# A change to a kernel

A Trainium2 kernel in Tile for eight cores. Each change is traced through the code before it is run; then its result is given, and at the end why.

## The inputs

From the reference program:

~~~python
D_MODEL = 1024
BATCH = 1
SEQ = 1024
DEPTH = 2
GRID_W = 64
CTX_LEN = 256
HEAD_DIM = 64
NA_HEADS = 6
NA_DIM = NA_HEADS * HEAD_DIM
NA_ROWS = 8
NA_COLS = 16
NA_QBLOCK = 16
NA_KSPAN = 32
HG_HEADS = 6
HG_DK = 64
HG_DV = 64
HG_DIM = HG_HEADS * HG_DV
HG_CHUNK = 64
CONV_DIM = 256
CONV_WIDTH = 3
MIX_DIM = NA_DIM + HG_DIM + CONV_DIM
N_EXPERTS = 16
EXPERT_DIM = 512
EC_CAPACITY_FACTOR = 2
ROPE_BASE = 10000.0
NORM_EPS = 1e-6
N_MOD = 6
kernel_name = 'hybrid_na_hgrn2_shortconv_ecmoe_dit'
_drawn_inputs = setup_float32
def setup_float32(seed: int = 0) -> dict:
    key = jax.random.key(0)
    ks = jax.random.split(key, 20)
    nrm = jax.random.normal
    d = D_MODEL
    in_cols = sum(_in_sizes())
    return {
        'x': nrm(ks[0], (BATCH, SEQ, d), jnp.float32),
        'c': nrm(ks[1], (BATCH, d), jnp.float32),
        'ctx': nrm(ks[2], (BATCH, CTX_LEN, d), jnp.float32),
        'c_ctx': nrm(ks[3], (d,), jnp.float32),
        'w_mod': nrm(ks[4], (DEPTH, d, N_MOD * d), jnp.float32) * (0.5 * d ** -0.5),
        'b_mod': 0.02 * nrm(ks[5], (DEPTH, N_MOD * d), jnp.float32),
        'norm1_w': 1.0 + 0.1 * nrm(ks[6], (DEPTH, d), jnp.float32),
        'w_in': nrm(ks[7], (DEPTH, d, in_cols), jnp.float32) * d ** -0.5,
        'na_q_norm': 1.0 + 0.1 * nrm(ks[8], (DEPTH, HEAD_DIM), jnp.float32),
        'na_k_norm': 1.0 + 0.1 * nrm(ks[9], (DEPTH, HEAD_DIM), jnp.float32),
        'na_rpb': 0.5 * nrm(ks[10], (DEPTH, NA_HEADS, 2 * NA_ROWS - 1, 2 * NA_COLS - 1), jnp.float32),
        'hg_lb_logits': nrm(ks[11], (2, DEPTH, HG_HEADS * HG_DK), jnp.float32),
        'hg_norm': 1.0 + 0.1 * nrm(ks[12], (DEPTH, HG_DV), jnp.float32),
        'conv_w': nrm(ks[13], (DEPTH, CONV_WIDTH, CONV_DIM), jnp.float32) * CONV_WIDTH ** -0.5,
        'w_out': nrm(ks[14], (DEPTH, MIX_DIM, d), jnp.float32) * MIX_DIM ** -0.5,
        'norm2_w': 1.0 + 0.1 * nrm(ks[15], (DEPTH, d), jnp.float32),
        'w_router': nrm(ks[16], (DEPTH, d, N_EXPERTS), jnp.float32) * d ** -0.5,
        'w_exp_gate': nrm(ks[17], (DEPTH, N_EXPERTS, d, EXPERT_DIM), jnp.float32) * d ** -0.5,
        'w_exp_up': nrm(ks[18], (DEPTH, N_EXPERTS, d, EXPERT_DIM), jnp.float32) * d ** -0.5,
        'w_exp_down': nrm(ks[19], (DEPTH, N_EXPERTS, EXPERT_DIM, d), jnp.float32) * EXPERT_DIM ** -0.5,
    }
def setup_float32(seed=0):
    import zlib
    import numpy as np
    out = dict(_drawn_inputs(seed))
    spreads = {}
    factors = {'ctx': 2.939, 'na_q_norm': 8.0, 'na_k_norm': 8.0, 'na_rpb': 6.267, 'hg_norm': 3.305}
    for name, (base, spread) in spreads.items():
        noise = np.random.default_rng([zlib.crc32(name.encode()), seed]).standard_normal(out[name].shape)
        drawn = base * np.exp(spread * noise) if base else spread * noise
        out[name] = jnp.asarray(drawn.astype(out[name].dtype))
    for name, factor in factors.items():
        out[name] = (out[name] * factor).astype(out[name].dtype)
    return out
def setup_inputs():
    return {k: jnp.asarray(v).astype(jnp.bfloat16) for k, v in setup_float32(0).items()}
~~~

## The kernel

This version passes the check below. Parts that the changes do not touch are left out, as marked.

~~~python
import numpy as np
# ... lines 2 to 7 stand in the diff
ALU = mybir.AluOpType
AX = mybir.AxisListType
G8 = [list(range(8))]
T, C, TC = 128, 32, 160
RB = 4
RSPLIT = 3
NEG = -1e30
FMIN = float(np.exp(-9.0))
def input_shard_spec():
    a = ("core_a", "core_b", "hbm")
    return {
        "x": (None, a, None),
        "ctx": (None, a, None),
        "w_mod": (None, None, a),
        "b_mod": (None, a),
        "w_exp_gate": (None, a, None, None),
        "w_exp_up": (None, a, None, None),
        "w_exp_down": (None, a, None, None),
    }
def _tables():
    t = {}
    eye = np.eye(128, dtype=np.float32)
    rot = np.zeros((128, 128), np.float32)
    for m in range(128):
        hb, i = divmod(m, 64)
        blk, j = divmod(i, 16)
        src = hb * 64 + (blk ^ 1) * 16 + j
        rot[src, m] = -1.0 if blk % 2 == 0 else 1.0
    bones = np.kron(np.eye(2), np.ones((64, 64))).astype(np.float32) / 64.0
    mk = np.zeros((128, 2, 128), np.float32)
    s = np.arange(128)
    same = (s[:, None] // 32) == (s[None, :] // 32)
    mk[:, 0] = same & (s[:, None] <= s[None, :])
    mk[:, 1] = same & (s[:, None] >= s[None, :])
    iota = np.tile(np.arange(128, dtype=np.float32), (128, 1))
    thr = np.where(s[None, :] < s[:, None], -1e-37, 0.0).astype(np.float32)
    sel = (s[:, None] % 32 == np.arange(32)[None, :]).astype(np.float32)
    flip = 8.0 * np.kron(np.eye(2), np.eye(64)[::-1]).astype(np.float32)
    t["cbf"] = np.concatenate([eye, bones, mk.reshape(128, -1), flip, sel], axis=1).astype(ml_dtypes.bfloat16)
    t["cb2"] = np.concatenate([iota, thr], axis=1).astype(ml_dtypes.bfloat16)
    cnt = np.tile(128.0 * (7 - np.arange(8, dtype=np.float32)), (128, 1))
    t["cf"] = np.concatenate([eye, rot, cnt], axis=1)
    inv = 10000.0 ** (-np.arange(16, dtype=np.float32) / 16.0)
    pc = np.zeros((8, 128, 320 + 192), np.float32)
    nam = np.full((8, 128, 10, 64), NEG, np.float32)
    for c in range(8):
        tok = np.arange(c * 128, c * 128 + 128)
        ar = (tok // 64).astype(np.float32)[:, None] * inv
        ac = (tok % 64).astype(np.float32)[:, None] * inv
        ang = np.concatenate([ar, ar, ac, ac], axis=-1).astype(np.float32)
        cs, sn = np.cos(ang).T, np.sin(ang).T
        pc[c, :, 0:128] = np.concatenate([cs, cs], 0)
        pc[c, :, 128:160] = 1.0
        pc[c, :, 160:288] = np.concatenate([sn, sn], 0)
        sm = np.zeros((2, 6, 16), np.float32)
        sm[0, 0:3, 0:8] = 1
        sm[0, 0:3, 8:8 + c] = 1
        sm[0, 3:6, 8:16] = 1
        sm[0, 3:6, c + 1:8] = 1
        sm[1, 0:3, 0:c] = 1
        sm[1, 3:6, 8 + c + 1:16] = 1
        pc[c, :, 320:] = sm.reshape(1, -1)
        kb = min(max(c - 2, 0), 3)
        for q in range(128):
            r, col = 2 * c + q // 64, q % 64
            rs = min(max(r - 4, 0), 8)
            w0 = min(max(col - 8, 0), 48)
            for j in range(10):
                if rs <= 2 * kb + j < rs + 8:
                    nam[c, q, j, w0:w0 + 16] = 0
    t["pc"] = pc
    t["nam"] = nam.reshape(8, 128, 640).astype(ml_dtypes.bfloat16)
    return t
def kernel(tc, ins, outs):
    nc = tc.nc
    V, S, Gp, PE = nc.vector, nc.scalar, nc.gpsimd, nc.tensor
    tabs = {k: nc.inline_tensor(v, name="tab_" + k) for k, v in _tables().items()}
    pid = nc.partition_id()
    kb = (0xFE40 >> (pid * 2)) % 4
    def exch(items):
        with tc.collective(replica_groups=G8, shared_outs=[it[0] for it in items], sems=len(items)) as cc:
            incs = []
            for sem, (o, i, kind, pat) in zip(cc.sems, items):
                incs.append(cc.remote_dma_broadcast_einops(o, i, remote_sem=sem, **{kind: pat}))
            for sem, inc, it in zip(cc.sems, incs, items):
                cc.wait_inc(sem, inc, acquire=[it[0]])
    from contextlib import ExitStack
    es = ExitStack()
    with es:
# ... lines 97 to 130 left out
        x_c = cp.tile([32, 1024], F32, name="x_c")
# ... lines 132 to 154 left out
        rel1 = (0x02444468 >> (pid * 4)) % 16
# ... lines 156 to 160 left out
        def rstd_(out, in_, scale):
            V.tensor_scalar(out, in_, scale, 1e-6, ALU.mult, ALU.add)
            return Gp.tensor_tensor(out, out, nhalf[0:out.shape[0]].to_broadcast(list(out.shape)), ALU.pow)
# ... lines 164 to 179 left out
        def load_win(l, gate=None, i0=0, i1=10, out=None):
            v_ = ins["w_in"][l].rearrange("(p k) n -> p k n", k=8)
            out = {} if out is None else out
            for i, ci in list(enumerate(WORD))[i0:i1]:
# ... lines 184 to 188 left out
        def adaln(l, wms, bm, mm):
# ... lines 190 to 195 left out
            exch([(modd[l][:].rearrange("a (r n) -> a r n", r=8), mm, "repeat", "R a n -> S a R n")])
        ET = mybir.EngineType
# ... lines 198 to 205 left out
        ss0 = cp.tile([128, 2], F32, name="ss0")
        bm0, mm0 = xbs[0:2, 2, 0:768], xn2[0:2, 1, 0:768]
        with ExitStack() as stk:
            cc0 = stk.enter_context(tc.collective(replica_groups=G8, shared_outs=[modd[0][:].rearrange("a (r n) -> a r n", r=8)], sems=1))
            stk.enter_context(tc.manual_schedule(engines={ET.SP, ET.Activation, ET.DVE, ET.Pool, ET.PE}))
# ... lines 211 to 221 left out
            for n, nm in enumerate(("norm1_w", "norm2_w")):
# ... lines 223 to 233 left out
            for n, nm in enumerate(("na_q_norm", "na_k_norm")):
# ... lines 235 to 246 left out
            V.tensor_copy(x_c[:], xcb)
            S.activation(xn0[:], x_l[:], AF.Square, accum_out=ss0[:, 0:1])
            S.activation(xn0c, x_c[:], AF.Square, accum_out=ss0[0:32, 1:2])
            rstd_(ss0[:, 0:1], ss0[:, 0:1], 1.0 / 1024)
            rstd_(ss0[0:32, 1:2], ss0[0:32, 1:2], 1.0 / 1024)
# ... lines 252 to 255 left out
            V.tensor_scalar(xn0[:], x_l[:], ss0[:, 0:1], None, ALU.mult)
            V.tensor_scalar(xn0c, x_c[:], ss0[0:32, 1:2], None, ALU.mult)
            V.tensor_tensor(mm0.rearrange("p (h f) -> p h f", h=2), pm[0:2].rearrange("p (h f) -> p h f", h=2)[:, :, 0:384], bm0.rearrange("p (h f) -> p h f", h=2), ALU.add)
            (sem,) = cc0.sems
            mo_ = modd[0][:].rearrange("a (r n) -> a r n", r=8)
            cc0.wait_inc(sem, cc0.remote_dma_broadcast_einops(mo_, mm0, remote_sem=sem, repeat="R a n -> S a R n"), acquire=[mo_])
            load_mc(0, nc.sync)
            nc.sync.dma_start(out=cbf[:], in_=tabs["cbf"][:])
            nc.sync.dma_start(out=pcs[:], in_=tabs["pc"][bass.ds(pid, 1)].rearrange("a p f -> (a p) f"))
# ... lines 265 to 284 left out
        for l in range(2):
# ... lines 286 to 300 left out
            def router_bp():
# ... lines 302 to 304 left out
                S.activation(brow[:, 0:nv], plb[:, 0:16 * nv].rearrange("p (v e) -> p v e", v=nv), AF.Copy, scale=-2.0)
            def router_x(v, np_, xt, xnb, xT):
                for kk in range(2):
# ... lines 308 to 314 left out
                    else:
                        S.activation(dst, src, AF.Copy)
                        S.activation(xnb[:], xt[:], AF.Square, accum_out=rst2[0:np_, v:v + 1])
                return rstd_(rst2[0:np_, v:v + 1], rst2[0:np_, v:v + 1], 1.0 / 1024)
            def router_l(v, np_, xt, xnb, af, xT):
# ... lines 320 to 326 left out
                S.activation(af[:], af[:], AF.Exp, bias=mxr[0:np_, 0:1], accum_out=mxr[0:np_, 1:2])
# ... lines 328 to 342 left out
            with tc.sbuf_pool(name="ap%d" % l, bufs=1, reuse_waits="tile") as ap:
# ... lines 344 to 364 left out
                manual = tc.manual_schedule(engines={ET.SP, ET.Activation, ET.DVE, ET.Pool, ET.PE})
# ... lines 366 to 373 left out
                attn = tc.collective(replica_groups=G8, shared_outs=[laall[:].rearrange("p r d g -> p r (d g)"), kall[:], kct[:], vcd[:], vall[:], kvall[0][:].rearrange("p r d v -> p r (d v)"), kvall[1][:].rearrange("p r d v -> p r (d v)"), zrcv[:]] + ([] if last else [mo1]), sems=8 if last else 9)
                with ExitStack() as stk:
                    cc = stk.enter_context(attn)
                    stk.enter_context(manual)
                    sems = list(cc.sems)
                    def exch_(items):
                        for o, i, kind, pat in items:
                            sem = sems.pop(0)
                            inc = cc.remote_dma_broadcast_einops(o, i, remote_sem=sem, **{kind: pat})
                            cc.wait_inc(sem, inc, acquire=[o])
                    hT = ap.tile([128, 8, 160], BF, name="hT", tag="hT")
                    layer_params()
                    if l == 0:
                        nc.sync.dma_start(out=nam[:], in_=tabs["nam"][bass.ds(pid, 1)].rearrange("a p f -> (a p) f"))
# ... lines 388 to 437 left out
                    def qk_proj(n, ci):
                        p = b1()
                        pfeat(ci, p)
                        S.activation(qkf[:, 2 * n], p[:, 0:480], AF.Copy)
                        S.activation(sq[:, 480 * n:480 * n + 480], p[:, 0:480], AF.Square)
# ... lines 443 to 491 left out
                    S.activation(v_l[:], pl[:, 0:384], AF.Copy)
                    S.activation(v_c[:], pc_[0:32, 0:384], AF.Copy)
                    exch_([
                        (laall[:].rearrange("p r d g -> p r (d g)"), lam[:].rearrange("p d g -> p (d g)"), "repeat", "R p f -> S p R f"),
                        (kall[:], qkT[:, 3:6, 0:128], "repeat", "R p b t -> S p b (R t)"),
                        (kct[:], qkT[:, 3:6, 128:160], "repeat", "R p b t -> S p b (R t)"),
                        (vcd[:], v_c[:], "repeat", "R p f -> S (R p) f"),
                        (vall[:], v_l[:], "repeat", "R p f -> S p R f"),
# ... lines 500 to 502 left out
                    S.activation(i_l[:], pl[:, 0:384], AF.Copy)
                    S.activation(i_c[:], pc_[0:32, 0:384], AF.Copy)
# ... lines 505 to 513 left out
                    S.activation(kc[:], ptc[0:32], AF.Copy)
# ... lines 515 to 517 left out
                    for g_, (kx, ix) in enumerate(((kl, i_l), (kc, i_c))):
# ... lines 519 to 523 left out
                    S.activation(summ[:, 1].rearrange("p d v -> p (d v)"), pkc[:, 512:896], AF.Copy)
                    exch_([
                        (kvall[0][:].rearrange("p r d v -> p r (d v)"), summ[:, 0].rearrange("p d v -> p (d v)"), "repeat", "R p f -> S p R f"),
                        (kvall[1][:].rearrange("p r d v -> p r (d v)"), summ[:, 1].rearrange("p d v -> p (d v)"), "repeat", "R p f -> S p R f"),
# ... lines 528 to 530 left out
                    S.activation(ee[:, 480:960], xi[:, 480:960], AF.Copy)
                    ph = b1()
                    pfeat(3, ph)
                    S.activation(hq[:], ph[:, 0:480], AF.Copy, scale=0.125)
# ... lines 535 to 626 left out
                    def na_r(h):
# ... lines 628 to 632 left out
                        S.activation(pb[:], sp[:, 0:896], AF.Exp, scale=0.125, bias=nm[:], accum_out=sums[:, h:h + 1])
                        pbs[h] = pb
                    pts = {}
                    def na_t(h, on_v):
# ... lines 637 to 643 left out
                        else:
                            S.activation(pt[:], ptp[:], AF.Copy)
# ... lines 646 to 655 left out
                    def ctx_s():
# ... lines 657 to 670 left out
                        for g_ in range(2):
                            S.activation(pb[:, g_], sp[:, 256 * g_:256 * g_ + 256], AF.Exp, scale=0.125, bias=nm[:, g_:g_ + 1], accum_out=sm[:, g_:g_ + 1])
# ... lines 673 to 738 left out
                    S.activation(u_s[:].rearrange("p b t -> p (b t)"), cps[1][:, 160:480], AF.Copy)
                    S.activation(bg[:].rearrange("p b t -> p (b t)"), cps[0][:, 0:320], AF.Copy)
# ... lines 741 to 747 left out
                    for i, col in enumerate((1, 128, 131, 162)):
                        V.tensor_copy(zs[:, :, i], zp[:, :, col])
                    exch_([(zrcv[:], zs[:].rearrange("p b i -> p (b i)"), "repeat", "R p f -> S p R f")])
# ... lines 751 to 815 left out
                    S.activation(klb[:], ptl[:], AF.Copy)
                    na_t(3, False)
                    na_a(5)
                    for d2 in range(3):
# ... lines 820 to 824 left out
                        S.activation(kv[:, 2 * d2:2 * d2 + 2].rearrange("p d c v -> p (d c v)"), pkv[:], AF.Copy)
# ... lines 826 to 870 left out
                    V.tensor_copy(zsel[:], zed[:, bass.ds(pid, 3)].rearrange("p r (b i) -> p r b i", b=2))
                    for i, (col, sl_, e_) in enumerate(((0, 0, 1), (129, 2, 0), (130, 0, 3), (163, 2, 2))):
# ... lines 873 to 883 left out
                    def gla_stats(np_, p):
# ... lines 885 to 887 left out
                        for hh in range(2):
                            S.activation(yv[:, hh], p[hh][0:np_, 0:192].rearrange("p (h v) -> p h v", h=3), AF.Square)
                        ms = ap.tile([128, 6], F32, name="ms", tag="ms", bufs=2)
                        V.tensor_reduce(ms[0:np_], y2, AX.X, ALU.add)
                        rstd_(ms[0:np_], ms[0:np_], 1.0 / 64)
# ... lines 893 to 917 left out
                    if not last:
                        sc_c = ap.tile([128, 6, 64], BF, name="sc1", tag="vct")
                        S.activation(sc_c[:].rearrange("p d v -> p (d v)"), pst1[:, 0:384], AF.Copy)
                    sc_l = ap.tile([128, 6, 64], BF, name="sc0", tag="v_l")
                    S.activation(sc_l[:].rearrange("p d v -> p (d v)"), pst[:, 0:384], AF.Copy)
# ... lines 923 to 942 left out
                    S.activation(mixT[:, 0:3], ptm[:, 0:3, 0:128], AF.Copy)
# ... lines 944 to 950 left out
                    S.activation(mixT[:, 3], ptm[:, 3, 0:128], AF.Copy)
# ... lines 952 to 970 left out
                    if not last:
                        exch_([(mo1, mm_, "repeat", "R a n -> S a R n")])
# ... lines 973 to 978 left out
                    if not last:
# ... lines 980 to 983 left out
                        S.activation(mixTc[:, 0:6], ptm2[:], AF.Copy)
                tc.hold_ready_signals(G8, hold.ins)
            with tc.sbuf_pool(name="ep%d" % l, bufs=1, reuse_waits="tile") as ap:
# ... lines 987 to 996 left out
                with ExitStack() as stk:
                    cc = stk.enter_context(tc.collective(replica_groups=G8, shared_outs=souts, sems=len(souts)))
                    stk.enter_context(tc.manual_schedule(engines={ET.SP, ET.Activation, ET.DVE, ET.Pool, ET.PE}))
                    sems = list(cc.sems)
                    def exch_(o, i, kind, pat):
                        sem = sems.pop(0)
                        inc = cc.remote_dma_broadcast_einops(o, i, remote_sem=sem, **{kind: pat})
                        cc.wait_inc(sem, inc, acquire=[o])
                    exch_(aw0[:], af0[:].rearrange("p (s e) -> p s e", s=8), "rearrange", "R p S e -> S p R e")
                    exch_(xall[:], xnb0[:], "repeat", "R p f -> S p R f")
# ... lines 1007 to 1033 left out
                    def rank_j(row, aw, rk, e, j, nj, lt, on_pool=False):
                        col = aw[:, j, e:e + 1]
                        jd = ap.tile([128, 128], BF, name="jd", tag="jd", bufs=2)
                        V.scalar_tensor_tensor(jd[:], row[:, 128 * j:128 * j + 128], col, thr, ALU.subtract, ALU.is_gt, accum_out=rk[:, 0, e, j:j + 1])
                        if j < nj - 1:
                            m_, o_ = 128 * (nj - 1 - j), loff(nj, j)
                            lj = lt[:, e, o_:o_ + m_]
                            if not on_pool:
                                V.tensor_scalar(lj, row[:, 128 * j + 128:nj * 128], col, 0.0, ALU.is_le, ALU.add, accum_out=rk[:, 1, e, j:j + 1])
                            else:
                                js = ap.tile([128, 512], BF, name="js", tag="js", bufs=2)
                                S.activation(js[:, 0:m_], lj, AF.Copy, accum_out=rk[:, 1, e, j:j + 1])
# ... lines 1046 to 1060 left out
                    if not last:
                        xct = ap.tile([32, 1024], F32, name="xct", tag="xcall")
                        def ctx_out(i):
# ... lines 1064 to 1067 left out
                            S.activation(xct[:, n0:n1], po2[0:32, 0:n1 - n0], AF.Copy)
# ... lines 1069 to 1097 left out
                    S.activation(rs16[:, 0, 0:512], prw[0][0][:], AF.Copy)
                    V.tensor_copy(rs16[:, 0, 512:1024], prw[0][1][:])
                    for hf in (1, 0):
                        S.activation(rs16[:, 1, 512 * hf:512 * hf + 512], prw[1][0][:, 512 * hf:512 * hf + 512], AF.Copy)
# ... lines 1102 to 1115 left out
                    if not last:
                        for eng, xs in ((Gp, slice(0, 512)), (V, slice(512, 1024))):
                            eng.tensor_tensor(xct[:, xs], xct[:, xs], grc[:, xs], ALU.mult)
                            eng.tensor_tensor(x_c[:, xs], x_c[:, xs], xct[:, xs], ALU.add)
                    rank_p(1, 3)
                    rank_oh(0, 8, rk0, prk0, oh0, 128)
                    if not last:
# ... lines 1123 to 1125 left out
                        router_x(1, 32, x_c, xnb1, xT1)
# ... lines 1127 to 1130 left out
                    if not last:
                        router_l(1, 32, x_c, xnb1, af1, xT1)
                        exch_(acd[:], af1[:].rearrange("p (s e) -> p s e", s=8), "rearrange", "R p S e -> S (R p) e")
                        exch_(xcd[:], xnb1[:], "repeat", "R p f -> S (R p) f")
# ... lines 1135 to 1150 left out
                    if not last:
# ... lines 1152 to 1160 left out
                        S.activation(rsc[:], prc[:], AF.Copy)
# ... lines 1162 to 1191 left out
                    def slot_major(v, e, nj, oh, cap):
# ... lines 1193 to 1199 left out
                        else:
                            S.activation(gts[v][0:cap, e], pg[0:cap], AF.Copy)
# ... lines 1202 to 1217 left out
                    def ffn_up(e):
                        for f2 in range(2):
                            pgu = b2()
                            for i, w in enumerate(ex[e]):
# ... lines 1222 to 1231 left out
                    def ffn_down(e):
                        for v, cap in reversed(vs):
                            ye = ap.tile([128, 1024], BF, name="ye%d_%d" % (v, e))
                            for hf in range(2):
# ... lines 1236 to 1239 left out
                                    V.tensor_scalar(ye[0:cap, 512 * hf:512 * hf + 512], py[0:cap, 0:512], vl[v][0:cap, e:e + 1], None, ALU.mult)
                                else:
                                    S.activation(ye[0:cap, 512 * hf:512 * hf + 512], py[0:cap, 0:512], AF.Copy, scale=vl[v][0:cap, e:e + 1])
                            ys[v].append(ye)
                    ffn_up(0)
                    gate_vals(0, 8, oh0, 128)
                    if not last:
                        vl[1] = ap.tile([128, 2], F32, name="vl1")
                        gate_vals(1, 2, oh1, 32)
                    ffn_up(1)
                    slot_major(0, 0, 8, oh0, 128)
                    if not last:
                        slot_major(1, 0, 2, oh1, 32)
                    ffn_down(0)
                    slot_major(0, 1, 8, oh0, 128)
                    if not last:
                        slot_major(1, 1, 2, oh1, 32)
                    ffn_down(1)
                    if not last:
                        late_params()
                NQ, QW = 4, 256
                yrcv = ap.tile([128, NQ, 8, QW], BF, name="yrcv", tag="big")
                ysnd = ap.tile([128, 8, 1024], BF, name="ysnd", tag="ysnd")
                souts = [yrcv[:, q] for q in range(NQ)]
                if not last:
                    ycs = ap.tile([128, 2, 1024], BF, name="ycs", tag="xcall")
                    ycd = nc.dram_tensor("ycd%d" % l, [256, 1024], BF)
                    ycg = nc.dram_tensor("ycg%d" % l, [256, 1024], BF)
                    ycr = ap.tile([128, 2, 1024], BF, name="ycr", tag="wd")
                    souts.append(ycg[:])
                else:
                    xf = ap.tile([128, NQ, 8, QW], BF, name="xf", tag="wd")
                    souts += [xf[:, q] for q in range(NQ)]
                with ExitStack() as stk:
                    cc = stk.enter_context(tc.collective(replica_groups=G8, shared_outs=souts, sems=len(souts)))
                    stk.enter_context(tc.manual_schedule(engines={ET.SP, ET.Activation, ET.DVE, ET.Pool, ET.PE}))
                    sems = list(cc.sems)
                    halves = [slice(0, 512), slice(512, 1024)]
                    quarts = [slice(QW * q, QW * q + QW) for q in range(NQ)]
                    if not last:
                        for j in range(2):
                            for hf, hs in enumerate(halves):
                                py = b1()
                                for e in range(2):
                                    PE.matmul(py[:], lhsT=gts[1][0:32, e, j], rhs=ys[1][e][0:32, hs], start=(e == 0), stop=(e == 1))
                                if hf:
                                    V.tensor_copy(ycs[:, j, hs], py[:])
                                else:
                                    S.activation(ycs[:, j, hs], py[:], AF.Copy)
                        nc.sync.dma_start(out=ycd[:].rearrange("(j p) f -> p j f", p=128), in_=ycs[:])
                    for q, qs in enumerate(quarts):
                        for j2 in range(4):
                            py = b1()
                            for jj in range(2):
                                for e in range(2):
                                    PE.matmul(py[:, QW * jj:QW * jj + QW], lhsT=gts[0][:, e, 2 * j2 + jj], rhs=ys[0][e][:, qs], start=(e == 0), stop=(e == 1), skip_group_check=True)
                            dst, src = ysnd[:, 2 * j2:2 * j2 + 2, qs], py[:].rearrange("p (j f) -> p j f", j=2)
                            if j2 % 2:
                                V.tensor_copy(dst, src)
                            else:
                                S.activation(dst, src, AF.Copy)
                        if q == 1 and not last:
                            exch_(ycg[:], ycd[:], "rearrange", "R (S p) f -> S (R p) f")
                            nc.sync.dma_start(out=ycr[:], in_=ycg[:].rearrange("(j p) f -> p j f", p=128))
                        exch_(yrcv[:, q], ysnd[:, :, qs], "rearrange", "R p S f -> S p R f")
                    def combine(np_, lhsT, srcs, gt, cs):
                        n = cs.stop - cs.start
                        pr_ = b1()
                        for i, src in enumerate(srcs):
                            PE.matmul(pr_[0:np_, 0:n], lhsT=lhsT, rhs=src, start=(i == 0), stop=(i == len(srcs) - 1))
                        tm = ap.tile([128, 512], F32, name="tm", tag="tm", bufs=2)
                        V.tensor_tensor(tm[0:np_, 0:n], pr_[0:np_, 0:n], gt[0:np_, cs], ALU.mult)
                        return tm[0:np_, 0:n]
                    if last:
                        xo = ap.tile([128, 1024], BF, name="xo")
                    else:
                        xn1 = xp.tile([128, 1024], F32, name="xn1", tag="wu0")
                        xn1c = xp.tile([32, 1024], F32, name="xn1c", tag="wu1")
                        ssq = cp.tile([128, NQ], F32, name="ssq")
                    def ctx_combine():
# ... lines 1320 to 1345 stand in the diff
~~~

## The check

Each version is built for the chip and then run in the instruction-level simulator with its race detector on. The run must end, and the outputs must be finite and agree with the reference within bounds. A version can fail by a data race, a semaphore race, a deadlock, NaN or inf, wrong values, a read of memory that it has not written, or a refusal by the build. The simulator fills memory that was never written with NaN and refuses most reads of bytes that still belong to an earlier tile. Tile gives a tile its slot at its first write; tiles of one tag take their slots in the order in which the code first writes them, while other ready work may be reordered; a deadlock over slots is found when the kernel is built. The race detector takes semaphore waits and drains, with what follows from them, as order. Queue order serves between TensorE's matmuls and transposes, except in the row-tile case below; on another engine it does not order a compute instruction's write after an earlier compute instruction's read, whatever the distance. It also counts as data races, when nothing orders them, two engines on one PSUM bank and 32-partition quadrant, reads included; two matmuls from different row tiles of one tiling mode into one bank and quadrant; and two Pool instructions in which different Q7 cores both read or both write the same 16 partitions, the cores being counted from each operand's start partition. A wait on an engine's compute instruction covers its earlier compute instructions. Most reads of SBUF or PSUM bytes last written under another tensor's name are refused, padding included.

## Change 1, to the kernel above

~~~diff
--- before.py
+++ after.py
@@ -2,6 +2,8 @@
 import ml_dtypes
 import concourse.bass as bass
 from concourse import mybir
+from concourse.libnrt import PhysicalAddress
+from concourse.replica_groups import get_dma_mask_from_physical, logical_to_physical_core_id
 BF = mybir.dt.bfloat16
 F32 = mybir.dt.float32
 AF = mybir.ActivationFunctionType
@@ -1320,26 +1322,38 @@
                         for hs in halves:
                             tm = combine(32, stack, [ycr[:, i, hs] for i in range(2)], grc, hs)
                             V.tensor_tensor(x_c[:, hs], x_c[:, hs], tm, ALU.add)
-                        S.activation(xn1c[:], x_c[:], AF.Square, accum_out=ss0[0:32, 1:2])
-                        rstd_(ss0[0:32, 1:2], ss0[0:32, 1:2], 1.0 / 1024)
-                        V.tensor_scalar(xn1c[:], x_c[:], ss0[0:32, 1:2], None, ALU.mult)
                     for q, qs in enumerate(quarts):
                         if q == 3 and not last:
                             ctx_combine()
                         tm = combine(128, identb, [yrcv[:, q, r] for r in range(8)], gr, qs)
                         if last:
                             V.tensor_tensor(xo[:, qs], x_l[:, qs], tm, ALU.add)
-                            exch_(xf[:, q], xo[:, qs], "repeat", "R p f -> S p R f")
+                            S.activation(xf[:, q, 0], xo[:, qs], AF.Copy)
                         else:
                             V.tensor_tensor(x_l[:, qs], x_l[:, qs], tm, ALU.add)
                             S.activation(xn1[:, qs], x_l[:, qs], AF.Square, accum_out=ssq[:, q:q + 1])
                     if not last:
+                        S.activation(xn1c[:], x_c[:], AF.Square, accum_out=ss0[0:32, 1:2])
                         V.tensor_reduce(ss0[:, 0:1], ssq[:], AX.X, ALU.add)
                         rstd_(ss0[:, 0:1], ss0[:, 0:1], 1.0 / 1024)
                         V.tensor_scalar(xn1[:], x_l[:], ss0[:, 0:1], None, ALU.mult)
+                        rstd_(ss0[0:32, 1:2], ss0[0:32, 1:2], 1.0 / 1024)
+                        V.tensor_scalar(xn1c[:], x_c[:], ss0[0:32, 1:2], None, ALU.mult)
                         xn0, xn0c = xn1, xn1c
                     if not last:
                         load_win(1, None, RB, 10, wins[1])
+                    if last:
+                        for arm in tc.SwitchCoreId([ET.Pool]):
+                            me = arm.logical % 8
+                            at_ = [logical_to_physical_core_id(arm.logical - me + r, arm.node_id_4) for r in range(8)]
+                            mask = [get_dma_mask_from_physical(p, at_[0]) for p in at_]
+                            root = PhysicalAddress.from_phys(at_[0], node_id=arm.node_id_4)
+                            for q, qs in enumerate(quarts):
+                                if me:
+                                    cc.remote_dma(xf[:, q, me], xo[:, qs], remote_sem=sems[q], pid=root.pnc, routing_id=root.rid, dma_engine_mask=mask[me])
+                                else:
+                                    cc.wait_inc(sems[q], sum(m.bit_count() for m in mask[1:]), acquire=[xf[:, q]])
                 if last:
+                  with tc.If(pid == 0):
                     for q, qs in enumerate(quarts):
                         nc.sync.dma_start(out=outs[0][0].rearrange("(r p) f -> p r f", p=128)[:, :, qs], in_=xf[:, q])
~~~

### Trace

1. Hunks in the diff's order.
 - Imports: `PhysicalAddress`, `get_dma_mask_from_physical`, `logical_to_physical_core_id`.
 - `ctx_combine`: the square, `rstd_` and scale of `x_c` leave it. They touch `xn1c` (tag `wu1`) and `ss0[0:32, 1:2]`.
 - Last layer, quarter loop: the broadcast `exch_(xf[:, q], xo[:, qs], ...)` becomes `S.activation(xf[:, q, 0], xo[:, qs], AF.Copy)`.
 - Layer 0, after the loop: the three moved lines are placed around the `ss0[:, 0:1]` chain.
 - Last layer: a per-core switch on Pool, with `cc.remote_dma` on seven cores and `cc.wait_inc` on one, over `sems[q]`.
 - Output: the four stores now sit under `tc.If(pid == 0)`.

2. Are the imported names shadowed or mistyped? In the printed lines each is used only in the switch: two as calls, and `PhysicalAddress.from_phys` once. The `if last:` / two-space `with` / deeper `for` nesting is legal Python. Whether the library provides these names is not printed.

3. The moved context norm. `ctx_combine()` still runs at `q == 3`, with two trips over `halves`. Each trip does `V.tensor_tensor(x_c[:, hs], x_c[:, hs], tm, ALU.add)`, so after it all 1024 columns of `x_c` are new.
 - The square `S.activation(xn1c[:], x_c[:], AF.Square, accum_out=ss0[0:32, 1:2])` now follows the whole quarter loop, so it reads the finished `x_c`. The cross-engine dependency from VectorE to ScalarE is a tracked one.
 - `xn1c` takes its `wu1` slot later, at this square. `xn1` has `wu0`, first written at q=0. The tags differ, so their relative order does not matter, and the square still precedes `load_win`, as before.

4. Queue orders after the move, layer 0.
 - ScalarE: four `xn1` squares, then the `xn1c` square.
 - VectorE: reduce into `ss0[:, 0:1]`, in-place scaling inside `rstd_`, `xn1` scale, in-place scaling of `ss0[0:32, 1:2]`, `xn1c` scale.
 - Pool: power on column 0, then power on column 1.

 Can these wait in a circle? VectorE's `xn1` scale waits for Pool's first power, which waits for VectorE's earlier `tensor_scalar`. VectorE's second `tensor_scalar` waits only for ScalarE's square. Pool's second power waits for that. Every edge goes to an earlier item, so there is no cycle.

 Do the columns clash? Column 0 and column 1 of `ss0` are separate bytes. The `xn1c` scale reads column 1 after Pool wrote it, across engines, hence with a semaphore. `xn0, xn0c = xn1, xn1c` comes after both writes. Values are unchanged.

5. Which semaphores does `sems[q]` name? In the last layer `souts` has `yrcv` quarters 0..3 and then `xf` quarters 0..3: eight outs, `sems=len(souts)` = 8, and `sems = list(cc.sems)`. `exch_` does `sems.pop(0)` and its closure reads the rebound `sems` and `cc`. The four `yrcv` calls pop entries 0..3; the `ycg` call is guarded by `not last`. Four entries remain, originals 4..7, matching the `xf` quarters. The removed broadcast used to pop them; indexing now leaves them in the list. So `sems[0]` is the semaphore for `xf[:, 0]` and `sems[3]` that for `xf[:, 3]`. No `yrcv` semaphore is reused.

6. Does the wait match the increments? On core 0, `me` = 0 and every q takes the else branch: `wait_inc(sems[q], sum(m.bit_count() for m in mask[1:]), ...)`. Cores 1..7 each issue one `remote_dma` per q to `root` with `dma_engine_mask=mask[me]`.
 - The mask list is computed in each arm from the same `at_` list against the same `at_[0]`, so the receiver's entries 1..7 are the senders' own masks.
 - The Trainium skill says a DMA's participating engines each post an increment, and that only the full count means the data landed. The printed threshold counts one per selected engine, summed over seven senders. No proper subset of senders reaches the total if each engine posts one.
 - Whether `remote_dma` posts exactly one per mask bit is in the builder and not printed. The count is at least consistent in form.

 Can different increments meet one wait? Only the full sum satisfies it, each quarter has its own semaphore, and each is used once. On cores 1..7 nothing waits on these semaphores and nothing raises them.

7. Is every byte of `xf` on core 0 written before the store? For q=0, row 0 comes from core 0's ScalarE copy and rows 1..7 from senders with `xf[:, q, me]`. The same holds for q=1 and q=3. Each slice is `[128, 256]` on both sides: `xf[:, q, me]` against `xo[:, qs]`, bf16 both. All 8 rows × 4 quarters are covered. The layout `(r p) f -> p r f` puts row r at tokens 128r, as the broadcast did with R in rank order; `at_[r]` gives rank r.

8. Does the local copy race with a remote write? Senders write rows 1..7 of core 0; core 0's ScalarE writes row 0. On core r > 0 ScalarE writes that core's own row 0, which no one targets. So the bytes are disjoint. On core 0 the Pool wait acquires all of `xf[:, q]`, including row 0. That is a later traced access overlapping ScalarE's write, so it is ordered behind it. The store reads `xf[:, q]` after the acquire and is ordered behind both.

9. May senders write core 0's `xf` before its slot is free? The tag `wd` held earlier weights. `xf` is still in `shared_outs` of the collective, the same declaration that covered the broadcast's remote writes. The readiness of that slot goes through the collective's entry, which is unaltered. By then core 0 must also have handed over `yrcv`.

10. Is `xo` complete before it is sent? `xo[:, qs]` is written by VectorE for q=0..3 in the loop; the switch stands after the loop and its transfers read `xo[:, qs]`, a tracked read on Pool behind VectorE. ScalarE's copy also only reads `xo`; two reads do not conflict. Nothing overwrites `xo` afterwards.

11. Operand legality: ScalarE copies SBUF bf16 to SBUF bf16, 256 contiguous elements. Pool only issues DMAs and waits, and touches no PSUM. The list for the switch is `[ET.Pool]`, and only `cc` calls occur inside. No tile grows, so there is no space sum.

12. Could cores deadlock? Senders wait for `xo` and the readiness already given; core 0 waits for senders. Core 0's own contribution to others, the `yrcv` exchange, precedes this. No sender waits for core 0's last step.

13. The result on seven cores. `tc.If(pid == 0)` leaves their `outs[0]` unwritten, where every core stored it before. If the check reads all eight copies, that gives unwritten data. No printed line says which copy is read. The kernel gives `input_shard_spec` for inputs only, and the output holds the full 1024 tokens from core 0 alone. The deliberate choice of one root fits a single read copy, without proving it.

14. Weighing. Semaphore indices, byte coverage, ordering and the moved norm all close on printed lines. The riskiest new access is the seven remote writes into `xf[:, q, me]` before the store. It is closed by `cc.wait_inc(sems[q], sum(m.bit_count() for m in mask[1:]), acquire=[xf[:, q]])`. Left open are the builder's per-mask increment, its acceptance of a switch in a manual schedule, and the unwritten copies on seven cores. The forecast is a pass.

Verdict before the run: it passes the check (chance of passing: 66 in 100).

### Result

The version passed the check.

## Why change 1 passed

A near version read memory that it had not written, or went out of bounds:

~~~text
concourse.bass_interp.WorkerFailure: Worker process crashed during simulation: 2 (exit code 1), 3 (exit code 1), 4 (exit code 1), 5 (exit code 1), 6 (exit code 1), 7 (exit code 1), 8 (exit code 1)
Worker 2 raised RuntimeError: Attempt to read data for sbuf tensor xf_4108 (id: 433) accessed memory that's potentially conflicting with
- wdt_3532 (line 1013, id: 391)
(The other workers' errors are in this exception's `raised`, and on stderr.)
~~~

From that version to this one:

~~~diff
--- before.py
+++ after.py
@@ -1355,4 +1355,5 @@
                                     cc.wait_inc(sems[q], sum(m.bit_count() for m in mask[1:]), acquire=[xf[:, q]])
                 if last:
+                  with tc.If(pid == 0):
                     for q, qs in enumerate(quarts):
                         nc.sync.dma_start(out=outs[0][0].rearrange("(r p) f -> p r f", p=128)[:, :, qs], in_=xf[:, q])
~~~

The place most likely to break is the final store on the seven non-root cores. There the last layer writes only `xf[:, q, 0]`, by `S.activation(xf[:, q, 0], xo[:, qs], AF.Copy)`. Rows 1 to 7 receive nothing, since the pushes go to `root` alone. The store reads all of `xf[:, q]`, and `xf` (tag `wd`) lies on bytes that the message gives to the earlier `wdt_3532`. `with tc.If(pid == 0):` keeps that read on the core whose eight rows all arrive.

The near version differs by that line only. Its run stopped in workers 2 to 8, seven of eight; the one error printed, worker 2's, is a read of `xf_4108` meeting bytes of `wdt_3532`. The message names the tensor, not the instruction, but the store is the only printed read of `xf`, and guarding it is the only difference between the failure and the pass.

On core 0, row 0 is ScalarE's and rows 1 to 7 come from the senders. `cc.wait_inc(sems[q], ..., acquire=[xf[:, q]])` executes nothing by default; it makes core 0's later reads of that quarter wait for the count. The store stands after the switch's join, where a reader waits for the largest total over the arms. That total is the sum announced in core 0's arm, with a separate semaphore per quarter.

On a chip. No chip run of this version is shown, and a pass in the simulator leaves that open.

The trace in hindsight. Steps 5 to 8 cover core 0's side: semaphore indices, counts, row coverage and the acquire. The near version shares all of that, so what separated the pass from the failure is the `tc.If` of step 13.

Step 8's "Pool wait" is false, and so is step 11's Pool that "waits" if `cc.wait_inc` is meant: here, on a semaphore of `cc.sems` and without `block_collective=True`, it executes nothing; the later store waits for the count.

Step 6's "On cores 1..7 nothing waits on these semaphores and nothing raises them" is false too: the switch's join pads the arms that announce less up to core 0's total, and every announced count is waited for at the end of the kernel.

Step 6's "Cores 1..7 each issue one `remote_dma` per q" fits the loop. Its one increment per mask bit, and step 9's readiness of the slot, were guesses about the builder.

Step 13 saw that `tc.If(pid == 0)` leaves seven outputs unwritten, but not that the same line keeps those cores from reading rows 1 to 7 of `xf`, which they never receive. The result settles step 13's doubt: the check accepts the unwritten copies. It also settles that the build accepts the switch.

To carry over. When a broadcast becomes a gather to one core, check every later read of the receive buffer on the other cores: rows that no longer arrive there can be memory never written or hold an earlier tile's bytes.
